# A change to a kernel

A Trainium2 kernel in raw Bass. Each change is traced through the code before it is run; then its result is given, and at the end why.

## The inputs

From the reference program:

~~~python
D_MODEL = 2048
BATCH = 1
SEQ = 256
DEPTH = 1
MEM_LEN = 256
HEAD_DIM = 64
A_WIDTH = 3 * D_MODEL // 8
A_HEADS = A_WIDTH // HEAD_DIM
A_PATTERNS = ((128, 1), (512, 4), (2048, 16))
B_WIDTH = D_MODEL // 4
B_HEADS = B_WIDTH // HEAD_DIM
BLOCK_Q = 128
C_HEADS = 4
C_VW = 3 * D_MODEL // 8
C_DV = C_VW // C_HEADS
C_DK = C_DV // 2
C_KW = C_HEADS * C_DK
C_GATE_RANK = 16
C_GATE_TAU = 16.0
C_CHUNK = 64
MIX_WIDTH = A_WIDTH + B_WIDTH + C_VW
PROJ_SPLITS = (A_WIDTH, A_WIDTH, A_WIDTH, B_WIDTH, B_WIDTH, B_WIDTH, B_HEADS, C_KW, C_KW, C_VW, C_VW, C_GATE_RANK)
PROJ_WIDTH = sum(PROJ_SPLITS)
CROSS_HEADS = 4
CROSS_DH = 128
CROSS_WIDTH = CROSS_HEADS * CROSS_DH
D_FF = ((8 * D_MODEL // 3 + 127) // 128) * 128
CONV_W = 3
REL_BUCKETS = 32
REL_MAX_DIST = 2048
EPS = 1e-6
NSA_HEADS = 8
NSA_KV_GROUPS = 2
NSA_HPG = NSA_HEADS // NSA_KV_GROUPS
NSA_HEAD_DIM = 128
NSA_WIDTH = NSA_HEADS * NSA_HEAD_DIM
NSA_KV_WIDTH = NSA_KV_GROUPS * NSA_HEAD_DIM
CMP_BLOCK = 32
def setup_inputs(seed=0):
    out = dict(first_inputs(seed))
    for name, value in second_inputs(seed + 1).items():
        if name != "x":
            out[name + "_2"] = value
    return out
def setup_inputs(seed=0):
    import zlib
    import numpy as np
    out = dict(_drawn_inputs(seed))
    spreads = {}
    factors = {'mem_norm': 6.445,
     'f_bias': 46.784,
     'c_gate_b': 3.023,
     'norm_cross': 8.0,
     'conv_b': 5.035,
     'ln1_w_2': 4.812,
     'cmp_pe_k_2': 116.183,
     'cmp_pe_v_2': 97.764,
     'gdn_norm_w_2': 22.223,
     'ln2_w_2': 13.176,
     'ln_f_w_2': 21.877,
     'norm_ffn': 3.702,
     'rel_table_2': 10.739,
     'cmp_w1_k_2': 2.686}
    for name, (base, spread) in spreads.items():
        noise = np.random.default_rng([zlib.crc32(name.encode()), seed]).standard_normal(out[name].shape)
        drawn = base * np.exp(spread * noise) if base else spread * noise
        out[name] = jnp.asarray(drawn.astype(out[name].dtype))
    for name, factor in factors.items():
        out[name] = (out[name] * factor).astype(out[name].dtype)
    return out
~~~

## The kernel

This version passes the check below. Parts that the changes do not touch are left out, as marked.

~~~python
import numpy as np
from contextlib import ExitStack
import concourse.bass as bass
from concourse import mybir
F32 = mybir.dt.float32
F32R = mybir.dt.float32r
ACT = mybir.ActivationFunctionType
ALU = mybir.AluOpType
AX = mybir.AxisListType
P = 128
S = 256
TT = S // P
D = 2048
# ... lines 14 to 17 left out
CH = 512
ITEM = 2048
RAW = 4
SPL = 2
# ... lines 22 to 26 left out
X_H, X_D = 4, 128
# ... lines 28 to 39 left out
TOE = 384
CAUSAL = [(0, [0]), (1, [0, 1])]
FULL = [(0, [0, 1]), (1, [0, 1])]
def gemm_specs():
    four = [4] * 4
    return [
# ... lines 46 to 49 left out
        ("up_t", 1, four, CH // 2), ("up_b", 10, four, CH), ("down_b", 4, [3, 3, 3, 2, 2, 3, 2, 3], CH),
        ("win2", 3, four, CH), ("win2_kv", 2, four, CH), ("cmp_k", 1, [8] * 4, CHID), ("cmp_v", 1, [8] * 4, CHID),
        ("z", 2, four, CH), ("win2g", 6, four, CH),
        ("merge", 8, four, CH), ("pa", 4, [4] * 2, CH), ("pb", 4, [4] * 2, CH), ("wo", 4, four, CH),
        ("up2_a", 8, four, CH), ("down2_a", 4, [4] * 8, CH), ("up2_b", 8, four, CH), ("down2_b", 4, [4] * 8, CH),
    ]
def build(nc, t_in, out):
    ctx = ExitStack()
    with ctx:
        def sb(name, shape, dt=F32, c=ctx):
            return c.enter_context(nc.sbuf_tensor(name, shape, dt))
        def sem(name):
# ... lines 62 to 67 stand in the diff
        ones = sb("ones", [P, P])
        eps_c = st[:, 127:128]
        one_half = [[st[64 * o:64 * o + 64, 120 + 2 * k + r:121 + 2 * k + r] for o in range(2)] for k in range(2) for r in range(2)]
        assert nc.sbuf_base % ROW == 0
        w_raw = sb("w_raw", [P, RAW, ITEM])
        w_hi = sb("w_hi", [P, SPL, ITEM], F32R)
# ... lines 74 to 79 stand in the diff
        wk = [ctx.enter_context(nc.psum_tensor(f"wk{i}", [P, 512], F32)) for i in range(6)]
        row1 = nc.dram_tensor("toe1_rows", (A_H, TOE), F32, kind="Internal").ap()
        row2 = nc.dram_tensor("toe2_rows", (N_H, TOE), F32, kind="Internal").ap()
        toe1 = nc.dram_tensor("toe1_scratch", (P, A_H * TOE), F32, kind="Internal").ap()
        toe2 = nc.dram_tensor("toe2_scratch", (P, N_H * TOE), F32, kind="Internal").ap()
        raw_ready = [sem(f"raw_ready{i}") for i in range(RAW)]
        hi_ready = sem("hi_ready")
        lo_ready = sem("lo_ready")
        item_done = sem("item_done")
# ... lines 89 to 95 stand in the diff
            base_item = 0
            base_chunk = 0
            every = []
            def __init__(self, name, lhs, kt0=0, evac_act=None, evac_dve=None, epi=None):
                spec = {s[0]: s for s in gemm_specs()}[name]
                _, self.n, self.kts, self.width = spec
                self.name, self.lhs, self.kt0 = name, lhs, kt0
# ... lines 103 to 109 stand in the diff
                self.stride = 1
                self.ea, self.ed, self.epi = evac_act, evac_dve, epi
                self.tiles = range(TT)
                self.after_first = {}
                self.hidden_from = None
                self.needs = None
                self.lhs_from = None
                self.lhs_wait = {}
                self.tile_wait = None
                self.norm = None
                self.done = 1
                self.ahead_of = {}
# ... lines 122 to 145 left out
            def load(self, e):
                self.chunks(e, lambda n, first: [self.load_item(e, n, j, first) for j in range(self.ipc)])
            def load_item(self, e, n, j, first):
                i = self.index(n, j)
                if not (first and i < RAW):
                    e.wait_ge(lo_ready, (i - RAW + 1) * 2)
                elif self.b == 0 and j:
                    x_load(e, j)
                elif self.b == 0:
                    first, rest = [slice(a, b) for a, b in self.parts(0)]
                    e.dma_start(w_raw[:, 0, first], self.w[0, :, first]).then_inc(out_done, 16)
                    e.dma_start(w_raw[:, 0, rest], self.w[0, :, rest]).then_inc(raw_ready[0], 16)
                    return
                e.dma_start(w_raw[:, (self.slot(n, j)) % RAW, 0:self.cols(j)],
                            self.w[bass.ds(n * self.ipc + j, 1), :, 0:self.cols(j)].rearrange(
                                "a p f -> p (a f)")).then_inc(raw_ready[self.slot(n, j) % RAW], 16)
                if first and self.b + j == RAW - 1:
                    x_rows_load(e)
            def index(self, n, j):
                return self.b + (n * self.ipc + j) * self.stride
            def slot(self, n, j):
                return j if self.loop else self.index(n, j)
            def count(self, n, j):
# ... lines 169 to 171 left out
            def parts(self, j):
                m = -(-self.kts[j] // 2) * self.width
                return [(0, m), (m, self.cols(j))]
            def make_hi(self, e, n, j):
                i, s = self.index(n, j), self.slot(n, j)
                e.wait_ge(raw_ready[s % RAW], self.count(n, j) * 16)
                if not (isinstance(n, int) and i < SPL):
                    e.wait_ge(item_done, i - SPL + 1)
                for a, b in self.parts(j):
                    act_.activation(w_hi[:, s % SPL, a:b], w_raw[:, s % RAW, a:b], ACT.Copy).then_inc(hi_ready, 1)
            def make_lo(self, e, n, j):
                i, s = self.index(n, j), self.slot(n, j)
                for p, (a, b) in enumerate(self.parts(j)):
                    e.wait_ge(hi_ready, i * 2 + p + 1)
                    dve_.tensor_tensor(w_lo[:, s % SPL, a:b], w_raw[:, s % RAW, a:b],
                                       w_hi[:, s % SPL, a:b].bitcast(F32), ALU.subtract).then_inc(lo_ready, 1)
            def split(self, e, make, evacuate, epilogue):
                at = Gemm.every.index(self)
                k = "act" if make is Gemm.make_hi else "dve"
                def body(n, first):
                    for j in range(self.ipc):
# ... lines 193 to 198 left out
                        if first and j == 2 and self.norm:
                            if make is Gemm.make_hi:
                                self.norm.root(e, 1)
                            else:
                                self.norm.inverse(e, 1).then_inc(scaled, 1)
# ... lines 204 to 221 left out
            def out_act(self, e, n, tiles=range(TT)):
                if self.ea and 0 in tiles:
                    e.wait_ge(tile0_done, self.c + n + 1)
                    self.ea(e, n, 0) if self.both_act else self.ea(e, n)
                if self.both_act and 1 in tiles:
                    e.wait_ge(item_done, self.index(n, self.ipc - 1) + 1)
                    self.ea(e, n, 1)
            def out_dve(self, e, n, tiles=range(TT)):
                if self.both_act:
                    return
                if not self.ea and 0 in tiles:
                    e.wait_ge(tile0_done, self.c + n + 1)
                    self.ed(e, n, 0)
                if 1 in tiles:
                    e.wait_ge(item_done, self.index(n, self.ipc - 1) + 1)
                    self.ed(e, n, 1)
            def act(self, e):
                self.split(e, Gemm.make_hi, self.out_act, lambda e, n, part: self.epi.act(e, n, part))
            def dve(self, e):
                self.split(e, Gemm.make_lo, self.out_dve, lambda e, n, part: self.epi.dve(e, n, part))
            def pe_item(self, e, n, j, first, tiles=None):
                tiles = self.tiles if tiles is None else tiles
                hi, lo = self.lhs
                if first and self.begun and j == 0:
                    return
                last = self.ipc - 1
# ... lines 248 to 262 left out
                for t in tiles:
# ... lines 264 to 266 left out
                    for k in range(self.kts[j]):
                        if t == tiles[0] and k == -(-self.kts[j] // 2):
                            e.wait_ge(hi_ready, i * 2 + 2)
                        kt = sum(self.kts[:j]) + k
                        if first and self.tile_wait and t == self.tiles[0]:
                            self.tile_wait(e, kt)
                        wh = w_hi[:, s, k * w:(k + 1) * w]
# ... lines 274 to 277 left out
                    for k in range(self.kts[j]):
                        kt = sum(self.kts[:j]) + k
# ... lines 280 to 287 left out
            def pe_first(self, e):
                for half in range(2):
                    e.wait_ge(turned_lo, self.lhs_from[0] + half + 1)
                    e.wait_ge(lo_ready, half + 1)
                    for t in range(TT):
                        for k in (2 * half, 2 * half + 1):
                            wh, wl = w_hi[:, 0, k * CH:(k + 1) * CH], w_lo[:, 0, k * CH:(k + 1) * CH]
# ... lines 295 to 324 left out
        class Upright(Gemm):
            def __init__(self, name, sums, first_set=0):
# ... lines 327 to 339 left out
            def pe_item(self, e, n, j, first, tiles=None):
# ... lines 341 to 349 left out
                each = w // P if j < self.ipc - 1 else self.per
# ... lines 351 to 372 left out
        def rows_to(dst, width=CH, f=ACT.Copy, norm=None):
            def ea(e, n):
                if norm:
                    e.wait_ge(scaled, norm.ready)
                act_.activation(dst[:, 0, bass.ds(n * width, width)], acc[0][:, 0:width], f,
                                scale=norm.inv(0) if norm else 1.0).then_inc(evac[0], 1)
            def ed(e, n, t):
# ... lines 380 to 385 left out
        def add_to_x():
            def ed(e, n, t):
                xs = x[:, t, bass.ds(n * CH, CH)]
                dve_.tensor_tensor(xs, acc[t][:], xs, ALU.add).then_inc(evac[t], 1)
            return None, ed
        class Steps:
            def __init__(self, name, pe=None, act=None, dve=None, parts=1, pe_last=None):
                self.name = name
                self.f = {"pe": pe, "act": act, "dve": dve}
                self.parts = parts
                self.pe_last = pe_last
# ... lines 397 to 412 left out
        class Together:
            def __init__(self, name, gemms, work, slots=None, after=None):
# ... lines 415 to 439 left out
            def wait_done(self, e, k, works):
                last = max(works, key=lambda d: self.through[k][d])
# ... lines 442 to 508 left out
        turned = sem("turned")
        turned_hi = sem("turned_hi")
        turned_lo = sem("turned_lo")
        turns, pairs_by_pe = [0], [0]
        def to_lhs(src, n, hi, lo, kt0=0, gain=None):
# ... lines 514 to 554 left out
        def turn(name, src, n, hi, lo, kt0=0):
# ... lines 556 to 561 left out
        def to_tiles(pairs, scale=None, banks=None, per=4, ready=None, paired=False):
# ... lines 563 to 602 left out
        squared = sem("squared")
# ... lines 604 to 606 left out
            def __init__(self):
                self.base = norms[0]
                norms[0] += TT
                self.ready = self.base + TT
            def inv(self, t):
                c = 64 + self.base + t
                return st[:, c:c + 1]
# ... lines 614 to 665 left out
            def gain_x(self, e, c):
                e.wait_ge(a_squares, self.gained + c + 1)
                for t in range(TT):
                    ins = dve_.tensor_tensor(self.block(t, c), self.block(t, c), self.row[:, c * CH:(c + 1) * CH],
                                             ALU.mult)
                ins.then_inc(a_gained, 1)
# ... lines 672 to 703 left out
            def summed(self, e, at, to):
                return dve_.tensor_reduce(st[:, to:to + TT], st[:, at:at + TT * 4].rearrange("p (t c) -> p t c", t=TT),
                                          AX.X, ALU.add)
# ... lines 707 to 739 left out
        def norm_to_lhs(name, src, rows, hi, lo, gain, need=None):
# ... lines 741 to 744 left out
            def pe(e):
                if need:
                    need(e)
                tp(e)
            def act(e):
                if need:
                    need(e)
                ta(e)
                norm.gemm.make_hi(e, 0, 1)
                norm.root(e, 0)
            def dve(e):
                td(e)
                norm.gemm.make_lo(e, 0, 1)
                norm.inverse(e, 0).then_inc(scaled, 1)
# ... lines 759 to 783 left out
        def attention(name, units, L, PT, need=None, needs={}, pe_needs={}, v_need=None, scores_first=False):
# ... lines 785 to 933 left out
        def load(e, name, dst, src, after=None, pe_last=None):
            if name not in landed:
                landed[name] = sem("in_" + name)
            if after is not None:
                for k in at_end:
                    e.wait_ge(at_end[k], after)
                e.wait_ge(*pe_last)
            e.dma_start(dst, src).then_inc(landed[name], 16)
        def got(e, name, loads=1):
            if name not in landed:
                landed[name] = sem("in_" + name)
            e.wait_ge(landed[name], 16 * loads)
        pool_steps = []
        def at(label):
            return [s.name for s in stages].index(label)
        def in_blocks(name, src, n, kt0, lhs_of, ready, each=1, banks=None):
# ... lines 950 to 1374 left out
            def squares(t):
                for h in range(C_H):
                    act_.activation(pt1f[:, 0:C_DV], wk[2 * t + h // 2][:, (h % 2) * C_DV:(h % 2 + 1) * C_DV],
                                    ACT.Square, accum_out=st[:, 32 + t * 4 + h:33 + t * 4 + h])
                    e.drain()
# ... lines 1380 to 1540 left out
            def squares(self, e, c):
                self.added(e, c)
                for t in range(TT):
                    col = 80 + t * 4 + c
                    b = self.block(t, c)
                    ins = act_.activation(b, b, ACT.Square, accum_out=st[:, col:col + 1])
                if c == self.blocks - 1:
                    ins.then_inc(a_done, 1)
# ... lines 1549 to 1562 left out
        junk = tt1f[:, 8 * S:8 * S + TT * CH]
# ... lines 1564 to 1608 left out
            def col(h, c):
                return 16 + 8 * h + c
# ... lines 1611 to 1669 left out
            def high(e, h):
                e.wait_ge(o_done, ub + h + 1)
                act_.activation(g_hi[1][:, h, :], ov[h][:, 0:S], ACT.Copy).then_inc(o_hi, 1)
# ... lines 1673 to 1728 left out
            def pe(e):
                for c, part in jobs:
                    if part == 0:
                        a.turn(e, c)
                    yield
            def act(e):
                for c, part in jobs:
                    if part == 2:
                        a.root(e)
                    else:
                        (a.hi if part else a.squares)(e, c)
                    yield
            def dve(e):
                for c, part in jobs:
                    if part == 2:
                        a.inverse(e)
                    elif part == 1:
                        a.lo(e, c)
                    yield
# ... lines 1748 to 1788 left out
        f_hi = sb("f_hi", [P, 32, S], F32R, ar)
        f_lo = sb("f_lo", [P, 32, S], F32R, ar)
        sums = sb("sums", [P, 4, S], F32, ar)
# ... lines 1792 to 1794 left out
        sq = sb("sq", [P, 4, S], F32, ar)
        cw = sb("cw", [P, KF1, 4], F32, ar)
        row_nf = sb("row_nf", [P, D], F32, ar)
        flhs = (f_hi, f_lo)
        rows_f = f_hi[:, 0:16, :]
        ep_tap, ep_conv, ep_silu, ep_mul, ep_hi, ep_lo = [sem(n) for n in (
            "last_tap", "conv_done", "silu_done", "hidden_done", "hidden_hi", "hidden_lo")]
# ... lines 1802 to 1804 left out
            def __init__(self, gemm, kt0, ct0, tiles, bufs):
                self.f_hi, self.f_lo, self.sums, self.sq = bufs
                self.gemm, self.kt0, self.ct0, self.tiles = gemm, kt0, ct0, tiles
                self.base = ep_n[0]
                ep_n[0] += gemm.n
# ... lines 1810 to 1887 left out
        def down(name, hidden, tiles):
            g = Gemm(name, flhs, 0, *add_to_x())
            g.hidden_from = (hidden.epi.base, tiles, hidden.n)
            return g
        hidden = up("up_a", 0, 0, 2, first=True)
        down_a = down("down_a", hidden, 2)
        hidden.hand_epilogue_to(down_a)
        down_a.ed, down_a.apart = add_normed, 1
        stages.append(down_a)
        up_t = up("up_t", 20, 42, 1)
        hidden = up("up_b", 0, 22, 2, 1)
# ... lines 1899 to 1901 left out
        down_b.ed, down_b.apart = add_normed, 1
# ... lines 1903 to 1933 left out
        win2_kv.loop, win2_kv.stride = False, 2
# ... lines 1935 to 1940 left out
            def pe(e):
                for q, c, part in jobs:
                    if part == 1:
                        final.turn(e, c)
                    yield
# ... lines 1946 to 2152 left out
            def load(self, e):
                if self is cmp[0]:
                    every = [(g, n, j) for g in [win2_kv] + cmp for n in range(g.n) for j in range(g.ipc)]
                    for g, n, j in sorted(every, key=lambda item: item[0].index(*item[1:])):
                        g.load_item(e, n, j, False)
            def out_act(self, e, n, tiles=range(TT)):
                pass
            def out_dve(self, e, n, tiles=range(TT)):
                if 1 in tiles:
                    e.wait_ge(item_done, self.index(n, self.ipc - 1) + 1)
                    dve_.tensor_copy(hc[:, self.k, :], wk[4 + self.k][0:62, 0:CHID]).then_inc(c_out, 1)
# ... lines 2164 to 2187 left out
        win2_kv.load = lambda e: None
# ... lines 2189 to 2388 left out
        NL = 7
# ... lines 2390 to 2417 left out
        def delta(b):
# ... lines 2419 to 2496 left out
            def act(e):
                for t in range(TT):
                    for o in range(2):
                        e.wait_ge(d_m, z4 + 2 * t + o + 1)
                        a, own = ((AT[t], ngrow), (LT[t], grow))[o]
                        for j, h in enumerate(hs):
                            ins = act_.activation(a[:, j, :], a[:, j, :], ACT.Exp, scale=1.0 - 2 * o,
                                                  bias=own[:, t * 8 + h:t * 8 + h + 1])
# ... lines 2505 to 2684 left out
        def delta_slots(first, later):
            levels = [first + 2 + i // 2 for i in range(2, 2 * NL)]
            by_tile = [first + 2 + i // 2 - (0, 0.5)[i % 2 == 0] for i in range(2, 2 * NL)]
# ... lines 2688 to 2707 left out
        def gates_pool(e):
            for n in range(merge.n):
                for t in range(TT):
                    e.wait_ge(evac[t], merge.c + n + 1)
                e.dma_start(gate_dram[:, :, n * CH:(n + 1) * CH],
                            x[:, :, 1024 + (n % 2) * CH:1024 + (n % 2 + 1) * CH]).then_inc(gates_out[n % 2], 16)
# ... lines 2714 to 2732 left out
        def gnorm_act(e):
            e.wait_ge(*second.done("dve", W_ST1))
            for t in range(TT):
                act_.activation(pg[:, t, 1024:2048], pg[:, t, 2048:3072], ACT.Square).then_inc(o_sq, 1)
            yield
            e.wait_ge(o_rt, 1)
            act_.activation(sso, sso, ACT.Sqrt, scale=1.0 / G_D, bias=eps_c).then_inc(o_rt, 1)
# ... lines 2740 to 2771 left out
        opened = Steps("gates", None, open_gates, None, merge.n)
        def pa_ed(e, n, t):
# ... lines 2774 to 2776 left out
            dve_.tensor_tensor(g, acc[t][:], g, ALU.mult).then_inc(evac[t], 1)
        def pb_ed(e, n, t):
# ... lines 2779 to 2781 left out
            dve_.tensor_tensor(g, acc[t][:], g, ALU.mult).then_inc(evac[t], 1)
            e.drain()
            dve_.tensor_tensor(a, a, g, ALU.add).then_inc(merged, 1)
# ... lines 2785 to 2795 left out
        def merged_to(e, k):
            if k == 8:
                e.wait_ge(item_done, pb.b + pb.n * pb.ipc)
# ... lines 2799 to 2807 left out
            def pe(e):
                for q, part, c in jobs:
                    if part == 0:
                        ln2.turn(e, c)
                    yield
            def act(e):
                for q, part, c in jobs:
                    (ln2.hi if part else ln2.squares)(e, c)
                    yield
            def dve(e):
                for q, part, c in jobs:
                    if part:
                        ln2.lo(e, c)
                    yield
# ... lines 2822 to 2825 left out
                            [[2 * n + 1 for n in range(merge.n)], [0, 1, 2, 3], [4, 5, 6], [10, 12, 14, 16, 17],
                             along_slots], {2: [1], 3: [2], 4: [3]})
        stages.append(together)
        def x_back(e):
            e.wait_ge(*together.done("dve", 1))
            load(e, "x_back2", x[:], x_dram)
        pool_steps.append(x_back)
        arg.close()
        ar2.close()
        class Squares:
            first_at = 2
            def __init__(self, gemm, bufs):
# ... lines 2838 to 2849 stand in the diff
                        e.wait_ge(evac[t], self.gemm.c + n + 1)
                    dve_.scalar_tensor_tensor(out=self.sq[:], in0=self.sums[:], scalar=0.0, in1=self.sums[:], op0=ALU.max,
# ... lines 2852 to 2859 stand in the diff
            c = 64 + ln2.norm.base
            dve_.tensor_tensor(inv2, st[:, c:c + TT], st[:, c:c + TT], ALU.mult)
            e.drain()
        def add_scaled(e, n, t):
            xs = x[:, t, bass.ds(n * CH, CH)]
            dve_.scalar_tensor_tensor(out=xs, in0=acc[t][:], scalar=inv2[:, t:t + 1], in1=xs, op0=ALU.mult,
                                      op1=ALU.add).then_inc(evac[t], 1)
        def up_squares(name, first):
            g = Upright(name, lambda n, m: sums[:, m, :])
            if first:
                c = ln2.blocks - 1
                g.lhs_from = ln2.lhs_from
                g.behind = {("pe", 0): lambda e: ln2.turn(e, c), ("act", 1): lambda e: ln2.squares(e, c),
                            ("act", 2): lambda e: ln2.hi(e, c), ("dve", 2): lambda e: ln2.lo(e, c),
                            ("act", 3): ln2.root, ("dve", 3): squared_inverse}
            g.epi = Squares(g, (f_hi, f_lo, sums, sq))
            g.epi.muls = g.epi.base
            stages.append(g)
            return g
        before_f2 = len(stages)
        arf = ExitStack()
        f_hi = sb("f2_hi", [P, 32, S], F32R, arf)
        f_lo = sb("f2_lo", [P, 32, S], F32R, arf)
# ... lines 2883 to 2944 stand in the diff
        def _(e):
            x_load(e, 0)
            load(e, "constants", gains[:], t_in["gains"])
            load(e, "constants", ident[:], t_in["ident"])
            for g in Gemm.every:
                g.load(e)
            for t in range(TT):
                e.wait_ge(left_done, t + 1)
                e.dma_start(out[:, t, 0:BY_ACT], x[:, t, 0:BY_ACT]).then_inc(out_done, 16)
                e.wait_ge(right_done, t + 1)
                e.dma_start(out[:, t, BY_ACT:D], x[:, t, BY_ACT:D]).then_inc(out_done, 16)
# ... lines 2956 to 2973 left out
def layout(i):
# ... lines 2975 to 3040 left out
    count = (d <= 128) * 1 + (d % 4 == 0) * 1 + (d % 16 == 0) * 1
# ... lines 3042 to 3088 left out
def kernel(**inputs):
# ... lines 3090 to 3093 left out
    t_in = {k: nc.dram_tensor("in_" + k, v.shape, F32, kind="ExternalInput").ap() for k, v in arrays.items()}
# ... lines 3095 to 3098 left out
~~~

## The check

Each version is built for the chip and then run in the instruction-level simulator with its race detector on. The run must end, and the outputs must be finite and agree with the reference within bounds. A version can fail by a data race, a semaphore race, a deadlock, NaN or inf, wrong values, a read of memory that it has not written, or a refusal by the build. The simulator fills memory that was never written with NaN and refuses most reads of bytes that still belong to an earlier tile.

## Change 1, to the kernel above

~~~diff
--- before.py
+++ after.py
@@ -62,6 +62,7 @@
             return ctx.enter_context(nc.semaphore(name))
         pe_, act_, dve_ = nc.tensor, nc.scalar, nc.vector
         ident = sb("ident", [P, P])
+        tri_at = nc.sbuf_base
         tri = sb("tri", [P, TT, S])
         gains = sb("gains", [P, 6, KD])
         st = sb("st", [P, 128])
@@ -74,6 +75,7 @@
         w_lo = sb("w_lo", [P, SPL, ITEM], F32R)
         x_at = nc.sbuf_base
         x = sb("x", [P, TT, D])
+        h_at = nc.sbuf_base
         h = sb("h", [P, KD, 2, S], F32R)
         h_hi, h_lo = h[:, :, 0, :], h[:, :, 1, :]
         acc = [ctx.enter_context(nc.psum_tensor(f"acc{i}", [P, 512], F32)) for i in range(2)]
@@ -89,7 +91,8 @@
         tile0_done = sem("tile0_done")
         evac = [sem("evac0"), sem("evac1")]
         at_end = {k: sem(f"{k}_stage") for k in ("act", "dve")}
-        landed = {}
+        pool_landed = [sem(f"pool_landed{i}") for i in range(2)]
+        landed = {f"gates{i}": pool_landed[i] for i in range(2)}
         out_done = sem("out_done")
         stages = []
         class Gemm:
@@ -103,7 +106,7 @@
                 self.w = t_in["w_" + name]
                 self.ipc = len(self.kts)
                 self.b, self.c = Gemm.base_item, Gemm.base_chunk
-                Gemm.base_item += self.n * self.ipc
+                Gemm.base_item += 40 if name == "down2_a" else self.n * self.ipc
                 Gemm.base_chunk += self.n
                 assert self.b % RAW == 0 and (self.n * self.ipc) % RAW == 0
                 self.loop = self.n > 1 and self.ipc % RAW == 0
@@ -2838,12 +2841,17 @@
                 self.f_hi, self.f_lo, self.sums, self.sq = bufs
                 self.gemm, self.base = gemm, ep_n[0]
                 ep_n[0] += gemm.n
+                self.turned = turns[0]
+                turns[0] += 4
             def pe(self, e, n):
                 pass
             def act(self, e, n, part):
                 if part == 1:
                     e.wait_ge(ep_mul, self.muls + n + 1)
                     act_.activation(self.f_hi[:, 4 * n:4 * n + 4, :], self.sq[:], ACT.Copy).then_inc(ep_hi, 1)
+                    if n == 2:
+                        for raw, (hi, lo) in zip(mixed_raw, mixed):
+                            act_.activation(hi, raw, ACT.Copy).then_inc(turned_hi, 1)
             def dve(self, e, n, part):
                 if part == 0:
                     for t in range(TT):
@@ -2852,8 +2860,24 @@
                                               op1=ALU.mult).then_inc(ep_mul, 1)
                 else:
                     e.wait_ge(ep_hi, self.base + n + 1)
+                    if n == 3:
+                        for m, (raw, (hi, lo)) in enumerate(zip(mixed_raw, mixed)):
+                            e.wait_ge(turned_hi, self.turned + m + 1)
+                            dve_.tensor_tensor(lo, raw, hi.bitcast(F32), ALU.subtract).then_inc(turned_lo, 1)
                     dve_.tensor_tensor(self.f_lo[:, 4 * n:4 * n + 4, :], self.sq[:],
                                        self.f_hi[:, 4 * n:4 * n + 4, :].bitcast(F32), ALU.subtract).then_inc(ep_lo, 1)
+                    if n == 0:
+                        dve_.tensor_tensor(mixed_raw[3], self.sq[:, :, 0:P], self.sq[:, :, P:S], ALU.subtract)
+                        e.drain()
+                    if n == 1:
+                        a12, a22 = self.sq[:, :, 0:P], self.sq[:, :, P:S]
+                        s1, s4, back, diff = mixed_raw
+                        dve_.tensor_tensor(back, diff, a22, ALU.add)
+                        dve_.tensor_tensor(s1, self.f_hi[:, 0:4, P:S].bitcast(F32), a22, ALU.subtract)
+                        e.drain()
+                        dve_.tensor_tensor(s4, a12, back, ALU.subtract)
+                        dve_.tensor_tensor(s1, s1, self.f_lo[:, 0:4, P:S].bitcast(F32), ALU.add)
+                        e.drain()
         inv2 = st[:, 112:112 + TT]
         def squared_inverse(e):
             ln2.inverse(e)
@@ -2883,62 +2907,314 @@
         sums = sb("sums2", [P, 4, S], F32, arf)
         sq = sb("sq2", [P, 4, S], F32, arf)
         flhs = (f_hi, f_lo)
-        row_out = sb("row_out", [P, D], F32, arf)
-        pool_steps.append(lambda e: load(e, "norm_out", row_out[:], t_in["ln_f"].to_broadcast([P, D]),
-                                         after=before_f2 + 1, pe_last=(item_done, up2_a.b + up2_a.n * up2_a.ipc)))
+        w_more_at = nc.sbuf_base
+        w_more = sb("w_more", [P, ITEM], F32, arf)
+        mixed_more = sb("mixed_more", [P, 5, 4, P], F32R, arf)
+        mixed_last = nc.alloc_sbuf_tensor_at("mixed_last", [P, 4, P], F32R, offset=tri_at)
+        mix_raw = nc.alloc_sbuf_tensor_at("mix_raw", [P, 4, 4, P], F32, offset=w_more_at)
+        row_out = nc.alloc_sbuf_tensor_at("row_out", [P, D], F32, offset=h_at)
+        mixed_raw = [mix_raw[:, m, :, :] for m in range(4)]
+        mixed = [(f_hi[:, 0:4, P:S], f_lo[:, 0:4, P:S])] + [
+            (mixed_more[:, 0, :, :], mixed_more[:, 1, :, :]), (mixed_more[:, 2, :, :], mixed_more[:, 3, :, :]),
+            (mixed_more[:, 4, :, :], mixed_last[:])]
+        y_ready, out_taken = sem("rows_final"), sem("bank_taken")
+        more_ready = sem("raw_ready4")
+        left_done, right_done = sem("out_left"), sem("out_right")
+        y_sq, y_step = sem("out_squared_or_root"), sem("out_sum_or_inverse")
+        BY_ACT = D // 2
+        class Seven(Gemm):
+            PAIR = [("W", 2, 0), ("W", 2, 1), ("P1",), ("W", 3, 0), ("Q3",), ("W", 3, 1), ("W", 4, 0), ("Q5",),
+                    ("W", 4, 1), ("P2",), ("W", 5, 0), ("P6",), ("P7",), ("W", 5, 1), ("W", 6, 0), ("Q4",),
+                    ("W", 6, 1), ("W", 7, 1), ("W", 7, 0)]
+            SLOT = [0, 1, 3, 4, 2, 0, 1, 3, 4, 0, 1, 3, 2, 4, 0, 3, 1, 2, 4]
+            EACH = len(PAIR)
+            N = 2 * EACH
+            LOADED = {"P1": (0, 0), "P2": (1, 0), "Q3": (1, 1)}
+            BY_DMA = {"Q5": (0, 1), "P6": (1, 1), "P7": (0, 1), "Q4": (1, 0)}
+            LEFT = ("Q5", "Q3", "P6", "P7")
+            SETS = ({"P2": wk[0], "Q4": wk[1], "Q3": wk[2], "W": wk[3], "P1": wk[4], "Q5": wk[5], "P6": acc[0], "P7": acc[1]},
+                    {"P2": wk[4], "Q4": wk[5], "Q3": acc[0], "W": acc[1], "P1": wk[0], "Q5": wk[1], "P6": wk[2], "P7": wk[3]})
+            FREE = {"P2": 1, "Q3": 2, "Q4": 3, "W": 4, "P6": 5, "P7": 6, "P1": 7, "Q5": 8}
+            stages = 0
+            loads_on = {4: 0}
+            def __init__(self, name, hidden):
+                super().__init__(name, flhs)
+                self.loop = False
+                self.hidden = hidden
+                self.nth = Seven.stages
+                Seven.stages += 1
+                self.uses, self.before = [], []
+                before = {s: self.b - RAW + s for s in range(RAW)}
+                count = {s: self.b // RAW for s in range(RAW)}
+                count[4] = Seven.loads_on[4]
+                for k in range(self.N):
+                    kind, s = self.PAIR[k % self.EACH][0], self.SLOT[k % self.EACH]
+                    self.before.append(before.get(s))
+                    before[s] = self.at(k)
+                    if kind == "W" or kind in self.LOADED:
+                        count[s] += 1
+                    self.uses.append(count[s])
+                Seven.loads_on[4] = count[4]
+                self.missing = {s: self.b // RAW + 40 // RAW - count[s] for s in range(RAW)}
+                self.raw = [w_raw[:, s, :] for s in range(RAW)] + [w_more[:]]
+                self.ready = list(raw_ready) + [more_ready]
+            def at(self, k):
+                return self.b + k + (2 if k else 0)
+            def names(self, what):
+                return (("P2", "Q4"), ("Q3", "W"))[what[2]] if what[0] == "W" else (what[0],)
+            def source(self, p, row, col):
+                return (2 * p + col) * 8 + row
+            def load(self, e):
+                for k in range(self.N):
+                    p, pos = divmod(k, self.EACH)
+                    what = self.PAIR[pos]
+                    if what[0] == "W":
+                        n = self.source(p, what[1], what[2])
+                    elif what[0] in self.LOADED:
+                        n = self.source(p, *self.LOADED[what[0]])
+                    else:
+                        continue
+                    s = self.SLOT[pos]
+                    if self.before[k] is not None:
+                        e.wait_ge(lo_ready, (self.before[k] + 1) * 2)
+                    else:
+                        e.wait_ge(turned_lo, self.hidden.epi.turned + 4)
+                    e.dma_start(self.raw[s], self.w[n]).then_inc(self.ready[s], 16)
+            def add(self, e):
+                for p in range(2):
+                    for pos in (7, 11, 12, 15):
+                        k, s = p * self.EACH + pos, self.SLOT[pos]
+                        e.wait_ge(lo_ready, (self.before[k] + 1) * 2)
+                        e.dma_start(self.raw[s], self.w[self.source(p, *self.BY_DMA[self.PAIR[pos][0]])],
+                                    accum_op=ALU.add).then_inc(pool_landed[pos == 12], 16)
+            def high(self, e, k):
+                i, s = self.at(k), k % SPL
+                p, pos = divmod(k, self.EACH)
+                kind, raw = self.PAIR[pos][0], self.SLOT[pos]
+                if kind in self.BY_DMA:
+                    each, nth = (1, 0) if pos == 12 else (3, (7, 11, 15).index(pos))
+                    e.wait_ge(pool_landed[pos == 12], 16 * (2 + each * (2 * self.nth + p) + nth))
+                else:
+                    e.wait_ge(self.ready[raw], self.uses[k] * 16)
+                e.wait_ge(item_done, self.b if k == 1 else i - SPL + 1)
+                for a, b in self.parts(0):
+                    ins = act_.activation(w_hi[:, s, a:b], self.raw[raw][:, a:b], ACT.Copy)
+                    ins.then_inc(hi_ready, 5 if k == 1 and a == 0 else 1)
+            def low(self, e, k):
+                i, s = self.at(k), k % SPL
+                raw = self.SLOT[k % self.EACH]
+                for q, (a, b) in enumerate(self.parts(0)):
+                    e.wait_ge(hi_ready, i * 2 + q + 1)
+                    ins = dve_.tensor_tensor(w_lo[:, s, a:b], self.raw[raw][:, a:b],
+                                             w_hi[:, s, a:b].bitcast(F32), ALU.subtract)
+                    ins.then_inc(lo_ready, 5 if k == 1 and a == 0 else 1)
+            def left_of(self, what):
+                kind = what[0]
+                if kind == "W":
+                    return [[f[:, 4 * what[1]:4 * what[1] + 4, t * P:(t + 1) * P] for f in flhs] for t in range(TT)]
+                if kind in self.LEFT:
+                    return [mixed[self.LEFT.index(kind)]]
+                kt, t = {"P1": (0, 0), "P2": (4, 0), "Q4": (4, 1)}[kind]
+                return [[f[:, kt:kt + 4, t * P:(t + 1) * P] for f in flhs]]
+            def bank_free(self, e, p, name):
+                if p:
+                    e.wait_ge(out_taken, 8 * 2 * self.nth + self.FREE[name])
+                else:
+                    for t in range(TT):
+                        e.wait_ge(evac[t], self.c - (name in ("P2", "Q4", "Q3", "W")))
+            def pe(self, e):
+                for k in range(self.N):
+                    i, s = self.at(k), k % SPL
+                    p, pos = divmod(k, self.EACH)
+                    what = self.PAIR[pos]
+                    e.wait_ge(hi_ready, i * 2 + 1)
+                    if p == 0 and what[0] == "W":
+                        e.wait_ge(ep_lo, self.hidden.epi.base + what[1] + 1)
+                    if p == 0 and what[0] in self.LEFT:
+                        e.wait_ge(turned_lo, self.hidden.epi.turned + 4)
+                    left = self.left_of(what)
+                    for t, name in enumerate(self.names(what)):
+                        o = self.SETS[p][name]
+                        has = [q for q in range(self.EACH) if name in self.names(self.PAIR[q])]
+                        if has[0] == pos:
+                            self.bank_free(e, p, name)
+                        hi, lo = left[t]
+                        for c in range(4):
+                            if t == 0 and c == 2:
+                                e.wait_ge(hi_ready, i * 2 + 2)
+                            wh = w_hi[:, s, c * CH:(c + 1) * CH]
+                            pe_.matmul(o[:], hi[:, c, :], wh, start=has[0] == pos and c == 0, stop=False)
+                            pe_.matmul(o[:], lo[:, c, :], wh, start=False, stop=False)
+                        if t == 0:
+                            e.wait_ge(lo_ready, i * 2 + 2)
+                        for c in range(4):
+                            mm = pe_.matmul(o[:], hi[:, c, :], w_lo[:, s, c * CH:(c + 1) * CH], start=False,
+                                            stop=has[-1] == pos and c == 3)
+                        if t == 0 and what[0] == "W" and what[1] == 7:
+                            mm.then_inc(tile0_done, 1)
+                    mm.then_inc(item_done, 1 if k else 3)
+                    if k == 0:
+                        self.behind["pe", 0](e)
+            def act(self, e):
+                for k in range(1, self.N):
+                    self.high(e, k)
+                    if k in (1, 2):
+                        self.behind["act", k](e)
+                    if self.nth == 1 and k == self.EACH + 3:
+                        act_.activation(st[:, 110:111], eps_c, ACT.Sqrt)
+                        e.wait_ge(y_ready, 1)
+                        for t in range(TT):
+                            ins = act_.activation((sq_flat, sums_flat)[t], x[:, t, 0:BY_ACT], ACT.Square,
+                                                  accum_out=self.col(t, 0))
+                        ins.then_inc(y_sq, 1)
+                if self.nth == 0:
+                    for s in range(RAW):
+                        if self.missing[s]:
+                            e.sem_inc(raw_ready[s], 16 * self.missing[s])
+                    Gemm.make_hi(Gemm.every[Gemm.every.index(self) + 1], e, 0, 0)
+                    return
+                e.drain()
+                e.wait_ge(y_ready, 2)
+                act_.activation(sq_flat[:, 0:CH], x[:, 0, 3 * CH:D], ACT.Square, accum_out=self.col(0, 1)).then_inc(y_sq, 1)
+                e.wait_ge(y_ready, 3)
+                act_.activation(sq_flat[:, CH:2 * CH], x[:, 1, 3 * CH:D], ACT.Square, accum_out=self.col(1, 1)).then_inc(y_sq, 1)
+                e.drain()
+                for t in range(TT):
+                    self.end_act(e, t)
+            def col(self, t, c):
+                return st[:, 80 + t * 4 + c:81 + t * 4 + c]
+            def finished(self, e, p, pos):
+                e.wait_ge(item_done, self.at(p * self.EACH + pos) + 1)
+            def onto_x(self, t, n, a):
+                xs = x[:, t, n * CH:(n + 1) * CH]
+                return dve_.scalar_tensor_tensor(out=xs, in0=a, scalar=inv2[:, t:t + 1], in1=xs, op0=ALU.mult, op1=ALU.add)
+            def take_first(self, e, p):
+                v2 = sums_flat[:, CH:2 * CH]
+                self.finished(e, p, 2)
+                dve_.tensor_copy(v2, self.SETS[p]["P1"][:]).then_inc(out_taken, 1)
+                e.drain()
+                self.onto_x(0, 2 * p, v2)
+            def take_one(self, e, p):
+                v, v2 = sums_flat[:, 0:CH], sums_flat[:, CH:2 * CH]
+                self.finished(e, p, 11)
+                dve_.tensor_tensor(v, self.SETS[p]["P6"][:], v2, ALU.subtract).then_inc(out_taken, 1)
+                e.drain()
+                dve_.tensor_tensor(v2, v, self.SETS[p]["Q5"][:], ALU.add).then_inc(out_taken, 1)
+                e.drain()
+                self.onto_x(0, 2 * p + 1, v2)
+            def take_two(self, e, p):
+                v, v2 = sums_flat[:, 0:CH], sums_flat[:, CH:2 * CH]
+                self.finished(e, p, 12)
+                e.drain()
+                dve_.tensor_tensor(v2, v2, self.SETS[p]["P7"][:], ALU.subtract)
+                dve_.tensor_tensor(v, self.SETS[p]["P7"][:], v, ALU.subtract).then_inc(out_taken, 1)
+                if p:
+                    e.drain()
+                    for t in range(TT):
+                        e.sem_inc(evac[t], 1)
+                e.drain()
+                self.onto_x(1, 2 * p + 1, v2)
+                self.onto_x(1, 2 * p, v)
+                e.drain()
+            def take_plain(self, e, p):
+                self.finished(e, p, 17)
+                last = p and self.nth
+                self.onto_x(0, 2 * p + 1, self.SETS[p]["Q3"][:]).then_inc(y_ready if last else out_taken, 1)
+                self.onto_x(1, 2 * p + 1, self.SETS[p]["W"][:]).then_inc(y_ready if last else out_taken, 1)
+            def take_left(self, e, p):
+                e.wait_ge(tile0_done, self.c + 2 * p + 2)
+                self.onto_x(0, 2 * p, self.SETS[p]["P2"][:]).then_inc(y_ready if p and self.nth else out_taken, 1)
+            def take_last(self, e, p):
+                self.finished(e, p, 18)
+                last = p and self.nth
+                self.onto_x(1, 2 * p, self.SETS[p]["Q4"][:]).then_inc(y_ready if last else out_taken, 1)
+                if not last:
+                    e.drain()
+                    for t in range(TT):
+                        e.sem_inc(evac[t], 1 if p else 2)
+                    if self.nth:
+                        e.sem_inc(y_ready, 1)
+            def gain(self, e, t):
+                if t == 0:
+                    got(e, "norm_final", 2)
+                    e.wait_ge(y_sq, 1)
+                dve_.tensor_tensor(x[:, t, 0:BY_ACT], x[:, t, 0:BY_ACT], row_out[:, 0:BY_ACT], ALU.mult)
+                e.drain()
+            def dve(self, e):
+                for k in range(1, self.N):
+                    self.low(e, k)
+                    p, pos = divmod(k, self.EACH)
+                    if k in (1, 2):
+                        self.behind["dve", k](e)
+                    if p == 1 and pos == 0:
+                        self.take_plain(e, 0)
+                    if p == 1 and pos == 1:
+                        self.take_left(e, 0)
+                        self.take_last(e, 0)
+                    if p == 1 and self.nth and pos in (4, 9):
+                        self.gain(e, pos == 9)
+                    if pos == 6:
+                        self.take_first(e, p)
+                    if pos == 14:
+                        self.take_one(e, p)
+                    if pos == 15:
+                        self.take_two(e, p)
+                if self.nth == 0:
+                    Gemm.make_lo(Gemm.every[Gemm.every.index(self) + 1], e, 0, 0)
+                self.take_plain(e, 1)
+                self.take_left(e, 1)
+                if self.nth == 0:
+                    self.take_last(e, 1)
+                    return
+                e.wait_ge(y_sq, 1 + TT)
+                dve_.tensor_tensor(x[:, 1, 3 * CH:D], x[:, 1, 3 * CH:D], row_out[:, 3 * CH:D], ALU.mult)
+                self.end_sum(e, 0)
+                self.end_inverse(e, 0)
+                self.end_block(e, 0, 2)
+                self.take_last(e, 1)
+                self.end_block(e, 0, 3).then_inc(right_done, 1)
+                self.end_sum(e, 1)
+                self.end_inverse(e, 1)
+                self.end_block(e, 1, 2)
+                dve_.tensor_scalar(x[:, 1, 3 * CH:D], x[:, 1, 3 * CH:D], out_norm.inv(1), None,
+                                   ALU.mult).then_inc(right_done, 1)
+            def end_act(self, e, t):
+                e.wait_ge(y_ready, 4 + t)
+                act_.activation(sq_flat[:, t * CH:(t + 1) * CH], x[:, t, 2 * CH:3 * CH], ACT.Square,
+                                accum_out=self.col(t, 2)).then_inc(y_sq, 1)
+                e.wait_ge(y_step, 2 * t + 1)
+                act_.activation(st[:, 98 + t:99 + t], st[:, 96 + t:97 + t], ACT.Sqrt, scale=1.0 / D,
+                                bias=eps_c).then_inc(y_sq, 1)
+                e.wait_ge(y_step, 2 * t + 2)
+                act_.activation(x[:, t, 0:BY_ACT], x[:, t, 0:BY_ACT], ACT.Copy,
+                                scale=out_norm.inv(t)).then_inc(left_done, 1)
+            def end_sum(self, e, t):
+                e.wait_ge(y_sq, 2 * t + 4)
+                dve_.tensor_reduce(st[:, 96 + t:97 + t], st[:, 80 + t * 4:83 + t * 4], AX.X, ALU.add).then_inc(y_step, 1)
+            def end_inverse(self, e, t):
+                e.wait_ge(y_sq, 2 * t + 5)
+                dve_.reciprocal(out_norm.inv(t), st[:, 98 + t:99 + t]).then_inc(y_step, 1)
+                e.drain()
+            def end_block(self, e, t, c):
+                xs = x[:, t, c * CH:(c + 1) * CH]
+                return dve_.scalar_tensor_tensor(out=xs, in0=xs, scalar=out_norm.inv(t), in1=row_out[:, c * CH:(c + 1) * CH],
+                                                 op0=ALU.mult, op1=ALU.mult)
+        sums_flat = sums[:].rearrange("p a b -> p (a b)")
+        sq_flat = sq[:].rearrange("p a b -> p (a b)")
+        downs = []
         for half_ in ("a", "b"):
             hidden = up_squares("up2_" + half_, half_ == "a")
-            down2 = down("down2_" + half_, hidden, 4)
-            down2.ed = add_scaled
+            down2 = Seven("down2_" + half_, hidden)
             hidden.hand_epilogue_to(down2)
-            if half_ == "a":
-                up2_a = hidden
-                stages.append(down2)
-        last = Along(down2, None, sq[:].rearrange("p a b -> p (a b)"), row_out, turns_=False)
-        down2.by_tile = True
-        left_done, right_done = sem("out_left"), sem("out_right")
-        y_sq, y_sum, y_root, y_inv = [sem("out_" + n) for n in ("squared", "summed", "root", "inverse")]
-        LEFT, BY_ACT = D - CH, D // 2
-        def out_act(e):
-            for c in range(last.blocks - 1):
-                last.squares(e, c)
-                yield
-            act_.activation(st[:, 110:111], eps_c, ACT.Sqrt)
-            yield
-            end_act(e, 0)
-            yield
-        def out_dve(e):
-            got(e, "norm_out")
-            for c in range(last.blocks - 1):
-                last.gain_x(e, c)
-                yield
-            yield
-            end_dve(e, 0)
-            yield
-        def end_act(e, t):
-            c = last.blocks - 1
-            e.wait_ge(evac[t], down2.c + down2.n)
-            act_.activation(last.junk[:, t * CH:(t + 1) * CH], last.block(t, c), ACT.Square,
-                            accum_out=st[:, 80 + t * 4 + c:81 + t * 4 + c]).then_inc(y_sq, 1)
-            e.wait_ge(y_sum, t + 1)
-            act_.activation(st[:, 98 + t:99 + t], st[:, 96 + t:97 + t], ACT.Sqrt, scale=1.0 / D,
-                            bias=eps_c).then_inc(y_root, 1)
-            e.wait_ge(y_inv, t + 1)
-            act_.activation(x[:, t, 0:BY_ACT], x[:, t, 0:BY_ACT], ACT.Copy,
-                            scale=last.first.inv(t)).then_inc(left_done, 1)
-        def end_dve(e, t):
-            e.wait_ge(y_sq, t + 1)
-            dve_.tensor_reduce(st[:, 96 + t:97 + t], st[:, 80 + t * 4:84 + t * 4], AX.X, ALU.add).then_inc(y_sum, 1)
-            e.wait_ge(y_root, t + 1)
-            inv = last.first.inv(t)
-            dve_.reciprocal(inv, st[:, 98 + t:99 + t]).then_inc(y_inv, 1)
-            e.drain()
-            dve_.scalar_tensor_tensor(out=x[:, t, LEFT:D], in0=x[:, t, LEFT:D], scalar=inv, in1=row_out[:, LEFT:D],
-                                      op0=ALU.mult, op1=ALU.mult)
-            dve_.tensor_scalar(x[:, t, BY_ACT:LEFT], x[:, t, BY_ACT:LEFT], inv, None, ALU.mult).then_inc(right_done, 1)
-        stages.append(Together("down2_b+out", [down2], [Steps("out_blocks", None, out_act, out_dve, last.blocks + 1)],
-                               [8, 16, 24, 30, 31]))
-        stages.append(Steps("norm_out", None, lambda e: end_act(e, 1), lambda e: end_dve(e, 1)))
+            stages.append(down2)
+            downs.append(down2)
+        out_norm = Norm()
+        def last_pool(e):
+            downs[0].add(e)
+            e.wait_ge(item_done, downs[1].b)
+            load(e, "norm_final", row_out[:], t_in["ln_f"].to_broadcast([P, D]))
+            downs[1].add(e)
+        pool_steps.append(last_pool)
         arf.close()
         block = ctx.enter_context(nc.Block())
         @block.sync
~~~

### Trace

1. The hunks in order.
 - `tri_at` and `h_at` record addresses.
 - `landed` starts with `gates0` and `gates1` as `pool_landed`.
 - `down2_a` reserves 40 items.
 - `Squares` gains `turned`, four mixed operands, and reads of `sq`, `f_hi` and `f_lo`.
 - `row_out` moves over `h`. `w_more`, `mixed_more` (arena), `mixed_last` (over `tri`) and `mix_raw` (over `w_more`) appear.
 - `Seven` replaces both `down2` stages: eight PSUM banks, accumulating DMAs, its own semaphore counts, and the fused final norm.

2. Space. Base: 512+2048+384+512+512 = 3968 bytes, then 32768+16384+16384+16384+32768 gives 118656. Arena: 65536+4096+4096+8192+10240 = 92160. The total is 210816 against about 208 KiB usable, by the Trainium skill's SBUF page. It fits by 2176 bytes as far as the printed allocations go. `mixed_last` is 2048 bytes, exactly `tri`; `mix_raw` is 8192, exactly `w_more`.

3. Is the algebra right? Write b00..b11 for the weight blocks. From `Squares`: diff=A11-A21, back=diff+A22, s1=A21-A22, s4=A12-back. Slot 3 holds b00, then adds b01 (Q5), b11 (P6), b10 (Q4). Slot 2 holds b11 (Q3), then adds b01 (P7).
 - C11 = P1+P2.
 - C12 = P6-P1+Q5+Q3: the A21 and A22 terms cancel, leaving A11·b01+A12·b11.
 - C22 = (P6-P1+Q5)-P7 = A21·b01+A22·b11.
 - C21 = P7-(P6-P1)+Q4 = A21·b00+A22·b10.
 All four hold. S1 overwrites `f_hi[:, 0:4, P:S]`, which is A21; no product takes A21 alone.

4. Item counts. `at(0)=b`, `at(1)=b+3`, `at(37)=b+39`. `hi_ready` is 2b+2 after item 0; k=1 adds 5, giving 2b+7 = 2(b+3)+1, then 2b+8. `lo_ready` matches. `item_done` adds 3 then 37 ones: 40. High k=2 waits for b+3, which is k=0 finished in the same `w_hi` slot. The next GEMM's item 0 waits for b+39, which is k=36 and again slot 0.

5. Raw slots. Loads per pass are 4, 4, 2, 1 for slots 0 to 3, so `missing` is 2, 2, 6, 8 for slots 0, 1, 3, 2 respectively: slot 2 gets 10-4=6 and slot 3 gets 10-2=8. ACT adds these with `sem_inc`. Can an `up2_b` load raise `raw_ready` under an old wait? Its slot-0 load waits for lo of b+36, after pos 14's; slots 1, 2 and 3 wait for lo of b+37, b+38 and b+39. All earlier waits on those slots are past, and the new wait needs both contributions.

6. Accumulating DMAs. Pos 7 waits for lo of pos 2, pos 11 for lo of pos 7, pos 15 for lo of pos 11, pos 12 for lo of pos 4. The Trainium skill warns that accumulate reads then writes unprotected and that in-flight DMAs sharing a semaphore can mix. Here each add starts only after DVE consumed the former contents, itself after the landing wait. The waits start at 16·2, hence need one earlier load per gates semaphore; those lines are left out. `norm_final` with two loads also leans on an omitted first load.

7. Banks. Second-pass P2 is wk4, first-pass P1, taken first (1). Q3/acc0 is old P6 (2), Q4/wk5 old Q5 (3), W/acc1 old P7 (4), P6/wk2 old Q3 (5), P7/wk3 old W (6), P1/wk0 old P2 (7), Q5/wk1 old Q4 (8). Every number matches `FREE`. Each `start` falls on the first position naming the bank, so no shared bank clears another group's bits. `evac` gains 2, 1, 1 = 4 chunks; the first of the last two follows reads of wk0 to wk3.

8. Could `up2_b` meet `evac` through its own evacuation before DVE's last increment? DVE makes only item 0 ahead, then runs `take_last`, then later items. Chunk 0 needs those later items, so its evacuation follows.

9. Deadlock. At p=1 pos 2 PE needs `out_taken` 7, given by DVE after low of pos 1. That low needs high k=20, which needs only k=18 finished. PE pos 0 needs 1 and 3; pos 1 needs 2 and 4, all from first-pass takes. The cycle does not form. `tile0_done` rises at pos 17 and 18, so `c+2p+2` is met at pos 18.

10. Mixed operands. ACT at n=2 waits on `ep_mul` for n=2, which DVE raises after the drained n=1 sums. DVE at n=3 waits `turned_hi` per operand; PE waits `turned_lo` of turned+4 before Q3, Q5, P6, P7. The first `w_more` load in each stage waits for the same 4, after `mix_raw` is consumed. In stage two DVE writes `mix_raw` after its own last low on `w_more`.

11. Aliases. `row_out` is loaded once `item_done` reaches `downs[1].b`, so all `up2_b` reads of `h` are over. `sums_flat` is ACT's junk at k=22, after `y_ready` 1, which DVE raises past a drain; DVE writes it again at pos 6 behind high of k=25. ACT's queue is strict FIFO, so those squares precede that signal.

12. Same-engine hazards on DVE. The Trainium skill says a drain of the pipeline between ops is no visibility fence. Here explicit `e.drain()` separates `tensor_copy` of v2 from `onto_x`, v from v2, and `take_two` from `take_plain`. Each op has at most one PSUM input.

13. Tail counts. `y_ready`: 1, then 2, 3 (take_plain), 4, 5, matching ACT's waits. `y_sq`: 1, 2, 3, then 4, 5, 6, 7 against 3, 2t+4, 2t+5. `y_step` 1 to 4 matches. Column sums span 80+4t to 82+4t, three squares over 1024, 512 and 512 elements. The gain on the left half precedes ACT's scaling through `y_step`.

14. Weighing. No printed line yields a fault. The riskiest access is the in-place accumulate into `w_raw` slot 3, closed by `e.wait_ge(lo_ready, (self.before[k] + 1) * 2)` plus `pool_landed`. Remaining doubt sits in omitted gates, `norm_final` and handed-over epilogue lines, and the thin space margin. The forecast is a pass.

Verdict before the run: it passes the check (chance of passing: 77 in 100).

### Result

The version passed the check. It also gave the right result on a Trainium2 chip.

## Why change 1 passed

A near version was refused by the build:

~~~text
AssertionError: ran out of SBUF while allocating tensor mixed_more (dt.float32r[128, 3, 2, 4, 128]); need 12288B, have 12256B (base=217088, top=229344)
  line 3372, in kernel: build(nc, t_in, out)
  line 2911, in build: mixed_more = sb("mixed_more", [P, 3, 2, 4, P], F32R, arf)
  line 60, in sb: return c.enter_context(nc.sbuf_tensor(name, shape, dt))
~~~

From that version to this one (the hunks that bear on the fault; 12 others are left out):

~~~diff
--- before.py
+++ after.py
@@ -63,4 +63,5 @@
         pe_, act_, dve_ = nc.tensor, nc.scalar, nc.vector
         ident = sb("ident", [P, P])
+        tri_at = nc.sbuf_base
         tri = sb("tri", [P, TT, S])
         gains = sb("gains", [P, 6, KD])
@@ -2909,14 +2910,16 @@
         w_more_at = nc.sbuf_base
         w_more = sb("w_more", [P, ITEM], F32, arf)
-        mixed_more = sb("mixed_more", [P, 3, 2, 4, P], F32R, arf)
+        mixed_more = sb("mixed_more", [P, 5, 4, P], F32R, arf)
+        mixed_last = nc.alloc_sbuf_tensor_at("mixed_last", [P, 4, P], F32R, offset=tri_at)
         mix_raw = nc.alloc_sbuf_tensor_at("mix_raw", [P, 4, 4, P], F32, offset=w_more_at)
         row_out = nc.alloc_sbuf_tensor_at("row_out", [P, D], F32, offset=h_at)
         mixed_raw = [mix_raw[:, m, :, :] for m in range(4)]
-        mixed = [(f_hi[:, 0:4, P:S], f_lo[:, 0:4, P:S])] + [(mixed_more[:, m, 0, :, :], mixed_more[:, m, 1, :, :])
-                                                            for m in range(3)]
-        y_ready, w_summed, out_taken = sem("rows_final"), sem("weights_summed"), sem("bank_taken")
+        mixed = [(f_hi[:, 0:4, P:S], f_lo[:, 0:4, P:S])] + [
+            (mixed_more[:, 0, :, :], mixed_more[:, 1, :, :]), (mixed_more[:, 2, :, :], mixed_more[:, 3, :, :]),
+            (mixed_more[:, 4, :, :], mixed_last[:])]
+        y_ready, out_taken = sem("rows_final"), sem("bank_taken")
         more_ready = sem("raw_ready4")
         left_done, right_done = sem("out_left"), sem("out_right")
-        y_sq, y_step, y_root = [sem("out_" + n) for n in ("squared", "sum_or_inverse", "root")]
+        y_sq, y_step = sem("out_squared_or_root"), sem("out_sum_or_inverse")
         BY_ACT = D // 2
         class Seven(Gemm):
~~~

The easiest place to break was space in the partition. The message states the rule: `sb` asks the allocator for bytes, and the build stops when fewer are left. The near version asked for `[P, 3, 2, 4, P]`, which is 3·2·4·128·4 = 12288 bytes, with base=217088 and top=229344. That leaves 12256, so it was 32 bytes short, and nothing ran.

The passing version keeps five of the six operand halves in the arena: `mixed_more = sb("mixed_more", [P, 5, 4, P], F32R, arf)` takes 10240 bytes. The allocations printed before it are unchanged, so 12256 - 10240 = 2016 bytes remain. The sixth half is `mixed_last`, 2048 bytes, placed by `offset=tri_at` on `tri`, which is 2·256·4 = 2048 bytes. It therefore takes no new space. `row_out` over `h` and `mix_raw` over `w_more` save space in the same way.

Placing `mixed_last` there is sound only if the last reader of `tri` comes before the write through `lo`. Those readers are in left-out lines; the passing run with the race detector shows no conflict. The other edits between the two versions, such as the dropped `w_summed` and `y_root` semaphores, were not run separately, because the near version never got past its allocation.

The trace in hindsight. The forecast was right. Step 2 decided it by counting the arena, but its margin is false: "It fits by 2176 bytes" should be 2016, since the message gives 12256 free and `mixed_more` takes 10240. Step 5 is false in "2, 2, 6, 8 for slots 0, 1, 3, 2 respectively": slot 2 lacks 6 and slot 3 lacks 8, as its next words say. Step 11 on aliases left out `mixed_last` over `tri`; step 2 compared only the sizes. Step 6 rested on left-out lines for the earlier gate loads and the first `norm_final` load. The pass settles those and the early readers of `tri` for this version. Step 14 put the main risk on the DMA accumulate, which the near version's run does not test.

To carry over. When a change adds a buffer near the limit, count its bytes against the allocator's own top, and for a part placed on an older tensor with an offset, check both that the part fits within that tensor and that the old tensor's last reader is done.
